# A change to a kernel

A Trainium2 kernel in raw Bass. Each change is traced through the code before it is run; then its result is given, and at the end why.

## The inputs

From the reference program:

~~~python
D_MODEL = 1024
BATCH = 1
SEQ = 128
DEPTH = 2
DEC_BATCH = 1
DEC_SEQ = 256
PAST_LEN = 128
GRID_W = 64
N_MIXERS = 2
N_HYENA_LAYERS = (DEPTH + 1) // 2
N_ATTN_LAYERS = DEPTH // 2
SHORT_CONV = 3
FILTER_HIDDEN = 64
N_BANDS = 16
POS_EMB_DIM = 1 + 2 * N_BANDS
DECAY_TARGET = 1e-2
FAST_DECAY_PCT = 0.3
SLOW_DECAY_PCT = 1.5
N_HEADS = 16
HEAD_DIM = D_MODEL // N_HEADS
WIN_ROWS = 8
WIN_COLS = 16
Q_BLOCK = 128
N_GROUPS = 4
EXPERTS_PER_GROUP = 4
N_EXPERTS = N_GROUPS * EXPERTS_PER_GROUP
TOP_K = 2
D_EXPERT = 512
DEEPNORM_ALPHA = (2 * DEPTH) ** 0.25
DEEPNORM_BETA = (8 * DEPTH) ** -0.25
LN_EPS = 1e-5
kernel_name = 'hybrid_hyena_natten_hmoe_diffusion_step'
~~~

The reference program's inputs, by name, type and shape:

~~~text
x_prompt: float32 [1, 128, 1024]
x_sample: float32 [1, 256, 1024]
cache_k: float32 [1, 1, 16, 128, 64]
cache_v: float32 [1, 1, 16, 128, 64]
c: float32 [1, 1024]
c_ctx: float32 [1024]
w_ada: float32 [2, 1024, 6144]
b_ada: float32 [2, 6144]
ln_g: float32 [2, 2, 1024]
ln_b: float32 [2, 2, 1024]
hy_w_in: float32 [1, 1024, 3072]
hy_b_in: float32 [1, 3072]
hy_conv_w: float32 [1, 3, 3072]
hy_conv_b: float32 [1, 3072]
hy_f_w1: float32 [1, 33, 64]
hy_f_b1: float32 [1, 64]
hy_f_w2: float32 [1, 64, 64]
hy_f_b2: float32 [1, 64]
hy_f_w3: float32 [1, 64, 2048]
hy_f_freq: float32 [1, 64]
hy_decay: float32 [1, 2048]
hy_d: float32 [1, 1024]
hy_w_out: float32 [1, 1024, 1024]
hy_b_out: float32 [1, 1024]
na_w_qkv: float32 [1, 1024, 3072]
na_b_qkv: float32 [1, 3072]
na_rpb: float32 [1, 16, 15, 31]
na_w_out: float32 [1, 1024, 1024]
na_b_out: float32 [1, 1024]
moe_w_group: float32 [2, 1024, 4]
moe_b_group: float32 [2, 4]
moe_w_expert: float32 [2, 1024, 16]
moe_b_expert: float32 [2, 16]
moe_w_up: float32 [2, 16, 1024, 1024]
moe_w_down: float32 [2, 16, 512, 1024]
~~~

## The kernel

This version passes the check below. Parts that the changes do not touch are left out, as marked.

~~~python
import math
from contextlib import ExitStack
import numpy as np
import concourse.bass as bass
from concourse import mybir
D = 1024
KT = D // 128
PROMPT, SAMPLE = 128, 256
TOK = PROMPT + SAMPLE
TT = TOK // 128
COND = [0, 1, 1]
DEPTH = 2
HEADS, DH = 16, 64
# ... lines 14 to 24 left out
ALPHA = (2 * DEPTH) ** 0.25
LN_EPS = 1e-5
PAD = TOK + 3
SEQ_AT = [(0, PROMPT, 1), (PROMPT, TOK, PROMPT + 2)]
# ... lines 29 to 52 stand in the diff
    return min(2 * n + 2, 2 * count - 1)
V_ADA, V_CC, V_CS, V_BQK = 0, 96, 104, 112
V_BIN, V_CW, V_CB = 128, 152, 224
DFT_COLS = 2560
# ... lines 57 to 59 left out
def shape_constants():
# ... lines 61 to 67 left out
    cp, sp = tables(PROMPT)
    dft = np.concatenate([tiles(cs), tiles(ss), tiles(cs.T / SAMPLE), tiles(ss.T / SAMPLE),
                          cp, sp, cp.T / PROMPT, sp.T / PROMPT], axis=1).astype(np.float32)
# ... lines 71 to 95 left out
def build(nc, A, y_prompt, y_sample, new_k, new_v):
# ... lines 97 to 101 left out
    with ctx:
        origin = (nc.sbuf_base + 31) // 32 * 32
        def at(name, shape, offset, dt=f32):
            return nc.alloc_sbuf_tensor_at(name, shape, dt, offset=origin + offset)
        RA = RING * 16384
        RX0 = RA + 12288 + 12384
        RTOK = RX0 + 12384
        RK = RTOK + 12288
        RM = RK + 24576
# ... lines 111 to 125 left out
        gath = at("gath", [128, 2, TT, D], RA)
# ... lines 127 to 142 left out
        rows = at("rows", [128, 3, D], RK)
# ... lines 144 to 146 left out
        dft = at("dft", [128, DFT_COLS], RM)
        tmp = at("tmp", [128, 2, 512], RM + 10240)
# ... lines 149 to 167 left out
        R = at("R", [128, 64], RM + 2112)
# ... lines 169 to 173 left out
        idx = at("idx", [128, 2, TT], RM + 4128, i32)
        pos = at("pos", [128, TT, 16], RM + 4160)
        wk = at("wk", [128, 2, TT], RM + 4352)
        xg = at("xg", [128, KT, SLOT_TOK], RM + 5888)
        sa = at("sa", [128, 4, SLOT_TOK], RM + 9984)
# ... lines 179 to 185 stand in the diff
        ident = at("ident", [128, 128], o); o += 512
        VT = at("VT", [128, 248], o); o += 992
        mod = [at(f"mod{l}", [128, 48, 2], o + 384 * l) for l in range(2)]; o += 768
        scond = at("scond", [128, KT, 2], o); o += 64
        cols = at("cols", [128, 8], o); o += 32
        band = at("band", [128, GRID_W], o); o += 256
# ... lines 192 to 198 stand in the diff
        credit = at("credit", [128, 8], o); o += 32
        assert origin + o <= nc.sbuf_usable_end, (origin + o, nc.sbuf_usable_end)
        ps = [ctx.enter_context(nc.psum_tensor(f"bank{i}", [128, 512], f32)) for i in range(8)]
        slots = nc.dram_tensor("slots", [(MAX_BLOCKS + 2) * SLOT_TOK, D], f32).ap()
        def sem(name):
            return ctx.enter_context(nc.semaphore(name))
        w_loaded = [sem(f"w_loaded{r}") for r in range(RING)]
        expert_done = [sem(f"expert_done{l}") for l in range(DEPTH)]
        group_ready = sem("group_ready")
        evacuated = [sem(f"evacuated{b}") for b in range(8)]
        first_in, x_in, filt_in, rows_in, moe_in, att_in, dft_in = (
            sem(n) for n in ("first_in", "x_in", "filt_in", "rows_in", "moe_in", "att_in", "dft_in"))
        scond_ready, mod_ready, cond_cols = sem("scond_ready"), sem("mod_ready"), sem("cond_cols")
        marg_ready, mh_ready, decay_ready, taps_ready = (
# ... lines 213 to 219 stand in the diff
            sem(n) for n in ("s_ready", "max_ready", "p_ready", "t_ready", "pt_ready", "pv_done", "o_evac", "bm_ready"))
        kv_out = sem("kv_out")
        zero_ready, zeros_out = sem("zero_ready"), sem("zeros_out")
        all_stored = sem("all_stored")
        blocks_done = sem("blocks_done")
        y_out = sem("y_out")
        moe_sems = []
# ... lines 227 to 233 stand in the diff
        def wait_weights(eng, i):
            eng.wait_ge(w_loaded[i % RING], 16 * (i // RING + 1))
        def wait_group(eng, g):
            eng.wait_ge(group_ready, g + 1)
        def wait_evacuated(eng, g):
            eng.wait_ge(evacuated[g % 8], g // 8 + 1)
        def wait_all_evacuated(eng, end):
            for g in range(end - 8, end):
                wait_evacuated(eng, g)
# ... lines 243 to 256 stand in the diff
            def wait_slot_free(i):
                j = i - RING
                if j < 0:
                    return
                for l in range(DEPTH):
                    m = W_AT[f"moe{l}"]
                    if m <= j < m + MOE_W:
                        sp.wait_ge(expert_done[l], (j - m) // 3 + 1)
                        return
                sp.wait_ge(group_ready, last_group(j) + 1)
            def load(i, src, k):
                wait_slot_free(i)
                sp.dma_start(w_view(i, k, 4096 // k), src.rearrange("(k p) n -> p k n", p=128)
                             ).then_inc(w_loaded[i % RING], 16)
            def experts(l):
                up, down = A["moe_w_up"][l], A["moe_w_down"][l]
                first = W_AT[f"moe{l}"]
                def piece(i, src, k, n, value):
                    sp.dma_start(w_view(i, k, n), src.rearrange("o (k p) n -> p (o k) n", p=128)
                                 ).then_inc(w_loaded[i % RING], 16)
                def expert(e, i0, free):
                    for c in range(3):
                        free(c)
                        src = (up[bass.ds(e, 1), :, c * FE:(c + 1) * FE] if c < 2 else down[bass.ds(e, 1), :, :])
                        piece(i0 + c, src, 8 if c < 2 else 4, 512 if c < 2 else 1024, None)
                for e in range(2):
                    expert(e, first + 3 * e, lambda c, e=e: wait_slot_free(first + 3 * e + c))
                with sp.Fori(1, EXPERTS // 2) as p:
                    for half in range(2):
                        expert(2 * p + half, first + 3 * half,
                               lambda c, half=half: sp.wait_ge(expert_done[l], 2 * p + half - 1) if c == 0 else None)
            sp.wait_ge(first_in, 128)
            for s in range(ADA_W):
                load(W_AT["ada0"] + s, A["w_ada"][0][:, s * 512:(s + 1) * 512], 8)
            for s in range(IN_W):
# ... lines 292 to 309 stand in the diff
                return pool.dma_start(dst, bass.AP(src.tensor, src.offset, [[0, 128], [1, n]]))
            pool.dma_start(feat[:], A["k_feat"]).then_inc(filt_in, 16)
# ... lines 312 to 318 left out
            pool.dma_start(dft[:], A["k_dft"]).then_inc(dft_in, 16)
            pool.dma_start(band[:], A["k_band"]).then_inc(dft_in, 16)
            pool.dma_start(tmp[0:1, :, :].rearrange("p a n -> p (a n)"), A["hy_d"]).then_inc(dft_in, 16)
            nc.gpsimd.memset(gate[:, 0, :], 0.0).then_inc(zero_ready, 1)
            pool.wait_ge(zero_ready, 1)
            pool.wait_ge(mod_ready, 1)
            pool.dma_start(slots.rearrange("(a p) d -> p a d", p=128),
                           gate[:, 0, :].unsqueeze(1).to_broadcast([128, (MAX_BLOCKS + 2) * SLOT_TOK // 128, D])
                           ).then_inc(zeros_out, 16)
            def load_rows(l, which, bias):
                if bias is not None:
                    row_to_all(rows[:, 0, :], bias, D).then_inc(rows_in, 16)
                row_to_all(rows[:, 1, :], A["ln_g"][l, which], D).then_inc(rows_in, 16)
# ... lines 332 to 338 stand in the diff
                row_to_all(br[:, 4:20], A["moe_b_expert"][l], 16).then_inc(moe_in, 16)
                pool.dma_start(mc[:], A["k_moe"]).then_inc(moe_in, 16)
# ... lines 341 to 344 left out
                for k in range(2):
                    for t in range(TT):
                        nc.gpsimd.indirect_dma_start(
                            out=slots[:, :], out_offset=bass.IndirectOffsetOnAxis(ap=idx[:, k, t:t + 1], axis=0),
                            in_=tok[:, t, :], in_offset=None).then_inc(S["slots_filled"], 16)
# ... lines 350 to 364 stand in the diff
                pool.dma_start(rpb[i * GRID_W:(i + 1) * GRID_W, :, :],
                               bass.AP(src.tensor, first, [[1, GRID_W], [RPB_H, HEADS], [1, RPB_WIN]])).then_inc(att_in, 16)
# ... lines 367 to 373 left out
            for n in range(2 * HEADS):
# ... lines 375 to 378 left out
                nc.gpsimd.tensor_tensor(
                    bm[:, n % 4, :].rearrange("p (r c) -> p r c", c=GRID_W),
                    bass.AP(win.tensor, win.offset, [list(win.ap[0]), [-RPB_C, ROWS], [-1, GRID_W]]),
                    band[:].unsqueeze(1).to_broadcast([128, ROWS, GRID_W]), ALU.add).then_inc(bm_ready, 1)
# ... lines 383 to 387 left out
        def _(pe):
            def bank(g):
                if g >= 8:
                    wait_evacuated(pe, g - 8)
                return ps[g % 8]
            def mm(out, lhsT, rhs, first=True, last=True):
                return nc.tensor.matmul(out, lhsT, rhs, start=first, stop=last)
            def ada(l, seg):
# ... lines 396 to 402 stand in the diff
                        for k in range(KT):
                            last = mm(out[0:2, :], scond[:, k, :], w[:, k, :], k == 0, k == KT - 1)
                        last.then_inc(group_ready, 1)
                    if n >= 1:
                        out = bank(G_AT[name] + ada_col(n - 1, count))
# ... lines 408 to 414 stand in the diff
                for c in range(2):
                    for h in range(2):
                        g = G_AT[name] + 2 * c + h
                        out = bank(g)
# ... lines 419 to 422 left out
            def transpose_tiles(name, src, count):
                for j in range(count):
                    out = bank(G_AT[name] + j)
# ... lines 426 to 428 left out
            def to_tokens(name, src):
                for t in range(TT):
                    for h in range(2):
                        out = bank(G_AT[name] + 2 * t + h)
# ... lines 433 to 443 left out
            mm(bank(G_AT["mlp"])[0:FH, 0:TOK], fw1[:], feat[:]).then_inc(group_ready, 1)
            pe.wait_ge(mh_ready, 1)
            mm(bank(G_AT["mlp"] + 1)[0:FH, 0:TOK], fw2[:], mh1[:]).then_inc(group_ready, 1)
# ... lines 447 to 479 left out
            for s in range(IN_W):
# ... lines 481 to 483 left out
                for f in range(4):
                    out = bank(G_AT["in"] + 4 * s + f)
# ... lines 486 to 489 left out
            to_tokens("ut", lambda j, t: uT[:, j, TILE_AT[t]:TILE_AT[t] + 128])
            wait_all_evacuated(pe, G_AT["dft"])
            spectrum("dft", tok, tok)
            pe.wait_ge(Y_ready, 6)
            for j in range(KT):
                out = bank(G_AT["inv"] + j)
                js = slice(j * 128, (j + 1) * 128)
# ... lines 497 to 501 left out
                        last = mm(out[:, 128:TOK], Y[:, 1 + q, r, js], (Ci, Si)[r][:, q, :], n == 0, n == 3)
                        n += 1
# ... lines 504 to 515 stand in the diff
            def moe(l):
                S = moe_sems[l]
# ... lines 518 to 524 stand in the diff
                out = bank(G_AT[f"logit{l}"])
                for t in range(TT):
# ... lines 527 to 529 left out
                if l == 0:
                    ada(1, 1)
                pe.wait_ge(M_ready, l + 1)
                out = bank(G_AT[f"rank{l}"])
# ... lines 534 to 539 left out
                    last = mm(out[:, 48:64], ones, Msel[:, u, :], u == 0, u == TT - 1)
                last.then_inc(group_ready, 1)
# ... lines 542 to 548 stand in the diff
                    for k in range(KT):
                        last = nc.tensor.transpose(ps[(0, 5)[k // 4]][:, (k % 4) * 128:(k % 4 + 1) * 128],
# ... lines 551 to 554 left out
                with pe.Fori(0, EXPERTS // 2) as p:
                    for half in range(2):
                        i0 = first + 3 * half
                        nb = pe.value_load(NBi[0:1, bass.ds(2 * p + half, 1)], min_val=1, max_val=MAX_NB)
                        base = pe.value_load(NBi[0:1, bass.ds(2 * p + half + 16, 1)], min_val=0, max_val=MAX_BLOCKS)
# ... lines 560 to 562 left out
                        wa, wb, wd = w_view(i0, 8, 512), w_view(i0 + 1, 8, 512), w_view(i0 + 2, 4, 1024)
# ... lines 564 to 579 left out
                                last.then_inc(S[f"y{h}_ready"], 1)
                        mm(ps[7][:, 0:2], ident[:], ident[:, 0:2]).then_inc(expert_done[l], 1)
# ... lines 582 to 590 stand in the diff
                i = W_AT["qkv"] + s
                wait_weights(pe, i)
                w = w_view(i, 8, 512)
                for f in range(4):
                    out = bank(G_AT["qk"] + 4 * s + f)
# ... lines 596 to 598 left out
            for h in range(2):
                i = W_AT["qkv"] + 4 + h
                wait_weights(pe, i)
                w = w_view(i, 8, 512)
                for t in range(TT):
                    out = bank(G_AT["v"] + TT * h + t)
# ... lines 605 to 639 left out
            def weigh(u):
# ... lines 641 to 646 left out
                hs = slice(h * DH, (h + 1) * DH)
# ... lines 648 to 663 left out
            wait_all_evacuated(pe, G_AT["out1"])
# ... lines 665 to 667 left out
        def _(act):
# ... lines 669 to 681 left out
            def ada(l, seg, from_=0, to=ADA_W + 1):
                name, first, count = ADA_SEG[l][seg]
                for n in range(from_, min(to, count + 1)):
# ... lines 685 to 691 stand in the diff
                        f = 4 * (first + n - 1)
                        wait_group(act, g)
                        nc.scalar.activation(mod[l][:, f:f + 4, :].rearrange("p f c -> p (f c)"), ps[g % 8][:, 0:8],
                                             ACT.Copy).then_inc(evacuated[g % 8], 1)
            ada(0, 0)
# ... lines 697 to 701 left out
            for t in range(TT):
                nc.scalar.activation(decay[:, t, :], dabs[:], ACT.Exp, scale=cols[:, t:t + 1]).then_inc(decay_ready, 1)
            act.wait_ge(taps_ready, 1)
            for n in range(12):
# ... lines 706 to 708 left out
                nc.scalar.activation(K[:, q, r, h * 512:(h + 1) * 512], ps[g % 8][:, :], ACT.Copy).then_inc(evacuated[g % 8], 1)
            def modulate_odd(name, l, shift, scale):
                for j in range(1, KT, 2):
                    g = G_AT[name] + j
                    wait_group(act, g)
                    for c, (a, b) in enumerate(((0, PROMPT), (PROMPT, TOK))):
                        last = nc.scalar.activation(hT[:, j, a:b], ps[g % 8][:, a:b], ACT.Identity,
                                                    bias=mod[l][:, shift + j, c:c + 1], scale=mod[l][:, scale + j, c:c + 1])
                    last.then_inc(evacuated[g % 8], 1)
# ... lines 718 to 720 left out
            for n in range(24):
# ... lines 722 to 725 left out
                for a, b, at_ in SEQ_AT:
                    last = nc.scalar.activation(zt[:, n % 2, at_:at_ + b - a], ps[g % 8][:, a:b], ACT.Identity,
                                                bias=VT[:, V_BIN + n:V_BIN + n + 1])
                last.then_inc(evacuated[g % 8], 1)
            act.wait_ge(z_used, 24)
            act.wait_ge(u_ready, 1)
            for n in range(6):
                g = G_AT["ut"] + n
# ... lines 734 to 749 stand in the diff
                act.wait_ge(ex_ready, l + 1)
                nc.scalar.activation(ex[:], ex[:], ACT.Exp).then_inc(ex_done, 1)
                for n in range(6):
                    g = G_AT[f"tok{l}"] + n
                    wait_group(act, g)
                    nc.scalar.activation(tok[:, n // 2, (n % 2) * 512:(n % 2 + 1) * 512], ps[g % 8][:, :], ACT.Copy
                                         ).then_inc(evacuated[g % 8], 1)
                if l == 0:
                    ada(1, 2)
                act.wait_ge(S["flip_ready"], 1)
                nc.scalar.activation(xg[:, 4:8, :].rearrange("p k s -> p (k s)"), ps[5][:, :], ACT.Copy).then_inc(S["xg_ready"], 1)
# ... lines 761 to 763 left out
                with act.Fori(0, total) as b:
# ... lines 765 to 768 left out
                    nc.scalar.activation(xg[:, 4:8, :].rearrange("p k s -> p (k s)"), ps[5][:, :], ACT.Copy).then_inc(S["xg_ready"], 1)
                    act.dma_start(xraw[:], slots[bass.ds(b * SLOT_TOK + 2 * SLOT_TOK, SLOT_TOK), :]).then_inc(S["xraw_in"], 16)
                    act.wait_ge(S["y1_ready"], b + 1)
                    act.wait_ge(S["y_stored"], b * 16 + 16)
                    nc.scalar.activation(ysb[:, 512:1024], ps[4][0:SLOT_TOK, :], ACT.Copy).then_inc(S["ysb1_ready"], 1)
                    act.wait_ge(S["ysb0_ready"], b + 1)
                    act.wait_ge(S["ysb1_ready"], b + 1)
                    act.dma_start(slots[bass.ds(b * SLOT_TOK, SLOT_TOK), :], ysb[:]).then_inc(S["y_stored"], 16)
                nc.scalar.activation(credit[:, 3:4], ident[:, 0:1], ACT.Copy).then_inc(blocks_done, 1)
# ... lines 778 to 784 stand in the diff
            for j in range(KT):
                g = G_AT["qk"] + KT + j
                wait_group(act, g)
                nc.scalar.activation(kT[:, j, :], ps[g % 8][:, 0:TOK], ACT.Identity,
                                     bias=VT[:, V_BQK + KT + j:V_BQK + KT + j + 1]).then_inc(evacuated[g % 8], 1)
# ... lines 790 to 793 left out
            for h in range(2):
                g = G_AT["kout"] + h
                wait_group(act, g)
                nc.scalar.activation(kctxT[:, 4 * h:4 * h + 4, :].rearrange("p j t -> p (j t)"), ps[g % 8][:, :], ACT.Copy
                                     ).then_inc(evacuated[g % 8], 1)
            for h in range(2):
                g = G_AT["kctx"] + h
                wait_group(act, g)
                nc.scalar.activation(kst[:, h * 512:(h + 1) * 512], ps[g % 8][:, :], ACT.Copy).then_inc(evacuated[g % 8], 1)
# ... lines 803 to 814 left out
            def flipped(u):
# ... lines 816 to 819 left out
                nc.scalar.activation(PT[:, u % 2, 0:n], ps[3 + u % 2][:, 0:n], ACT.Copy).then_inc(pt_ready, 1)
# ... lines 821 to 828 left out
        def _(dve):
            v = nc.vector
            steps = [0]
            def link(ins):
                steps[0] += 1
                ins.then_inc(dve_step, 1)
                dve.wait_ge(dve_step, steps[0])
            for g, n in ((0, 128), (1, 120)):
                wait_group(dve, g)
                last = v.tensor_copy(VT[:, 128 * g:128 * g + n], ps[g][:, 0:n])
                last.then_inc(evacuated[g], 1)
# ... lines 840 to 843 left out
            def ada(l):
                name, _, count = ADA_SEG[l][-1]
                wait_all_evacuated(dve, G_AT[name] + 2 * count)
                link(v.tensor_tensor(mod[l][:], mod[l][:], VT[:, V_ADA + 48 * l:V_ADA + 48 * l + 48].unsqueeze(2
                                     ).to_broadcast([128, 48, 2]), ALU.add))
                link(v.tensor_scalar_add(mod[l][:, 8:16, :], mod[l][:, 8:16, :], 1.0))
                v.tensor_scalar_add(mod[l][:, 32:40, :], mod[l][:, 32:40, :], 1.0).then_inc(mod_ready, 1)
                dve.wait_ge(mod_ready, l + 1)
            dve.wait_ge(filt_in, 144)
            v.scalar_tensor_tensor(out=dabs[:], in0=dabs[:], scalar=-1.0, in1=dabs[:], op0=ALU.mult, op1=ALU.max).then_inc(dabs_ready, 1)
# ... lines 854 to 859 left out
            for n in range(2):
                g = G_AT["mlp"] + n
                wait_group(dve, g)
                v.tensor_scalar(marg[:], ps[g % 8][0:FH, 0:TOK], fcol[:, n:n + 1], fcol[:, 2:3], ALU.add, ALU.mult
                                ).then_inc(evacuated[g % 8], 1)
# ... lines 865 to 870 left out
            for t in range(TT):
                dve.wait_ge(decay_ready, t + 1)
                for h in range(2):
                    hs = slice(h * 512, (h + 1) * 512)
                    g = G_AT["filt"] + 4 * t + 2 * h
                    for d in range(2):
                        wait_group(dve, g + d)
                        v.tensor_tensor(ftmp[:, d, :], ps[(g + d) % 8][:, :],
                                        decay[:, t, d * D + h * 512:d * D + (h + 1) * 512], ALU.mult
                                        ).then_inc(evacuated[(g + d) % 8], 1)
# ... lines 881 to 888 left out
            v.tensor_tensor(hsum[0:1, 1, :], hsum[0:1, 1, :], skip, ALU.add).then_inc(taps_ready, 1)
            dve.wait_ge(taps_ready, 1)
            def gates(name):
                for n in range(4):
                    g = G_AT[name] + n
                    wait_group(dve, g)
                    v.tensor_copy(gate[:, n // 2, (n % 2) * 512:(n % 2 + 1) * 512], ps[g % 8][:, :]).then_inc(evacuated[g % 8], 1)
            def modulate_even(name, l, shift, scale):
                for j in range(0, KT, 2):
# ... lines 898 to 902 left out
                    last.then_inc(evacuated[g % 8], 1)
# ... lines 904 to 909 left out
            for n in range(24):
# ... lines 911 to 914 left out
                W = PAD - 2
# ... lines 916 to 919 left out
                dst = (x0T[:, j, 1:1 + W], uT[:, j, 1:1 + W], a[:, 1:1 + W])[part]
                v.scalar_tensor_tensor(out=dst, in0=z[:, 2:2 + W], scalar=tap[2], in1=a[:, 1:1 + W],
                                       op0=ALU.mult, op1=ALU.add).then_inc(z_used, 1)
                dve.wait_ge(z_used, n + 1)
                if part == 2:
                    ins = v.tensor_tensor(uT[:, j, 1:1 + W], uT[:, j, 1:1 + W], a[:, 1:1 + W], ALU.mult)
                    if j == KT - 1:
                        ins.then_inc(u_ready, 1)
                    else:
                        link(ins)
            for n in range(6):
                q, h = divmod(n, 2)
                hs = slice(h * 512, (h + 1) * 512)
                gc = G_AT["dft"] + 2 * n
# ... lines 934 to 936 left out
                link(v.tensor_tensor(Y[:, q, 0, hs], uc[:, :], K[:, q, 0, hs], ALU.mult))
                v.tensor_tensor(Y[:, q, 1, hs], uc[:, :], K[:, q, 1, hs], ALU.mult).then_inc(evacuated[gc % 8], 1)
                link(v.tensor_tensor(tmp[:, 0, :], us[:, :], K[:, q, 1, hs], ALU.mult))
                v.tensor_tensor(tmp[:, 1, :], us[:, :], K[:, q, 0, hs], ALU.mult).then_inc(evacuated[(gc + 1) % 8], 1)
                wait_evacuated(dve, gc)
                wait_evacuated(dve, gc + 1)
                link(v.tensor_tensor(Y[:, q, 0, hs], Y[:, q, 0, hs], tmp[:, 0, :], ALU.subtract))
                v.tensor_tensor(Y[:, q, 1, hs], Y[:, q, 1, hs], tmp[:, 1, :], ALU.add).then_inc(Y_ready, 1)
                dve.wait_ge(Y_ready, n + 1)
            for j in range(KT):
                g = G_AT["inv"] + j
                wait_group(dve, g)
# ... lines 949 to 987 stand in the diff
                link(v.reduce_max(mx[:, 7, :], sc4[:], AX))
                link(v.tensor_tensor(dst, sc4[:], mx[:, 7, :].unsqueeze(2).to_broadcast([128, TT, 4]), ALU.is_equal))
            def moe(l):
# ... lines 991 to 996 left out
                v.tensor_tensor(Lg[:], ps[g % 8][:, 0:60].rearrange("p (t n) -> p t n", t=TT),
                                br[:].unsqueeze(1).to_broadcast([128, TT, 20]), ALU.add).then_inc(evacuated[g % 8], 1)
# ... lines 999 to 1003 left out
                link(v.tensor_tensor(pick, Lg[:, :, 4:20].rearrange("p t (g j) -> p t g j", g=4),
                                     ohg[:].unsqueeze(3).to_broadcast([128, TT, 4, 4]), ALU.mult))
                link(v.tensor_reduce(esel[:], pick.rearrange("p t g j -> p t j g"), AX, ALU.add))
# ... lines 1007 to 1015 left out
                v.tensor_tensor(Msel[:], M1[:], M2[:], ALU.add).then_inc(M_ready, 1)
# ... lines 1017 to 1019 left out
                v.tensor_tensor(ex[:, 12:15], mx[:, 2, :], mx[:, 1, :], ALU.subtract).then_inc(ex_ready, 1)
                g = G_AT[f"rank{l}"]
                wait_group(dve, g)
                v.tensor_copy(R[:], ps[g % 8][:, 0:64]).then_inc(evacuated[g % 8], 1)
# ... lines 1024 to 1042 left out
                v.tensor_copy(idx[:], idxf[:]).then_inc(idx_ready, 1)
                dve.wait_ge(ex_done, l + 1)
                link(v.tensor_reduce(mx[:, 3, :], ex[:, 0:12].rearrange("p (t g) -> p t g", t=TT), AX, ALU.add))
                link(v.tensor_scalar_add(mx[:, 4, :], ex[:, 12:15], 1.0))
                link(v.tensor_tensor(mx[:, 3, :], mx[:, 3, :], mx[:, 4, :], ALU.mult))
                link(v.reciprocal(wk[:, 0, :], mx[:, 3, :]))
                link(v.tensor_tensor(wk[:, 1, :], wk[:, 0, :], ex[:, 12:15], ALU.mult))
                v.memset(credit[:, 2:3], 0.0).then_inc(S["y_stored"], 16)
# ... lines 1051 to 1055 left out
                with dve.Fori(0, total) as b:
                    dve.wait_ge(S["b_ready"], b + 1)
                    dve.wait_ge(S["sa_ready"], b + 1)
                    v.tensor_tensor(he[:].rearrange("p f s -> p (f s)"), sa[:].rearrange("p f s -> p (f s)"),
                                    ps[2][:, 0:4 * SLOT_TOK], ALU.mult).then_inc(S["he_ready"], 1)
                    flipped(b + 2)
                    dve.wait_ge(S["y0_ready"], b + 1)
# ... lines 1063 to 1086 stand in the diff
                g = G_AT["qk"] + j
                wait_group(dve, g)
                v.tensor_scalar(qT[:, j, :], ps[g % 8][:, 0:TOK], VT[:, V_BQK + j:V_BQK + j + 1], DH ** -0.5,
                                ALU.add, ALU.mult).then_inc(evacuated[g % 8], 1)
            dve.wait_ge(att_in, 80)
            for n in range(6):
                g = G_AT["v"] + n
                h, t = divmod(n, TT)
                hs = slice(h * 512, (h + 1) * 512)
                wait_group(dve, g)
                v.tensor_tensor(tok[:, t, hs], ps[g % 8][:, :], bv[:, hs], ALU.add).then_inc(evacuated[g % 8], 1)
            units = TT * HEADS
            def maximum(u):
# ... lines 1100 to 1102 left out
                if u >= HEADS:
                    m = u - HEADS
                    dve.wait_ge(bm_ready, m + 1)
                    link(v.tensor_tensor(s[:, 0:256], s[:, 0:256], bm[:, m % 4, :], ALU.add))
                    n = 384
                v.reduce_max(nmax[:, u:u + 1], s[:, 0:n], AX, negate=True).then_inc(max_ready, 1)
            def heads_out(o):
                dve.wait_ge(p_ready, 8 * o + 8)
                link(v.reciprocal(rden[:, 8 * o:8 * o + 8], den[:, 8 * o:8 * o + 8]))
                dve.wait_ge(pv_done, 8 * o + 8)
                t, h = divmod(o, 2)
                v.tensor_tensor(otok[:, t, h * 512:(h + 1) * 512].rearrange("p (h d) -> p h d", d=DH),
                                ps[5 + o % 3][:, :].rearrange("p (h d) -> p h d", d=DH),
                                rden[:, 8 * o:8 * o + 8].unsqueeze(2).to_broadcast([128, 8, DH]), ALU.mult
# ... lines 1117 to 1122 left out
            for j in range(KT):
                g = G_AT["ot"] + j
# ... lines 1125 to 1131 stand in the diff
        "hy_f_freq", "hy_decay", "hy_d", "hy_w_out", "hy_b_out",
        "na_w_qkv", "na_b_qkv", "na_rpb", "na_w_out", "na_b_out",
        "moe_w_group", "moe_b_group", "moe_w_expert", "moe_b_expert", "moe_w_up", "moe_w_down"]
_OUTS = [("y_prompt", (1, PROMPT, D)), ("y_sample", (1, SAMPLE, D)),
         ("new_k", (1, 1, HEADS, PROMPT, DH)), ("new_v", (1, 1, HEADS, PROMPT, DH))]
def kernel(**inputs):
# ... lines 1138 to 1148 left out
    return tuple(r.results[0][f"out_{n}"] for n, _ in _OUTS)
~~~

## The check

Each version is built for the chip and then run in the instruction-level simulator with its race detector on. The run must end, and the outputs must be finite and agree with the reference within bounds. A version can fail by a data race, a semaphore race, a deadlock, NaN or inf, wrong values, a read of memory that it has not written, or a refusal by the build. The simulator fills memory that was never written with NaN and refuses most reads of bytes that still belong to an earlier tile.

## Change 1, to the kernel above

~~~diff
--- before.py
+++ after.py
@@ -29,24 +29,27 @@
 TILE_AT = [1, PROMPT + 2, PROMPT + 2 + 128]
 NEG = -1.0e30
 RING = 6
+ADA_EARLY = 6
 ADA_W, IN_W, OUT_W, QKV_W = 12, 6, 2, 6
 MOE_W = 3 * EXPERTS
 W_AT, W_N = {}, {}
 _at = 0
-for _name, _n in [("ada0", ADA_W), ("in", IN_W), ("out0", OUT_W), ("ada1", ADA_W), ("moe0", MOE_W),
-                  ("qkv", QKV_W), ("out1", OUT_W), ("moe1", MOE_W)]:
+for _name, _n in [("ada0", ADA_W), ("in", IN_W), ("out0", OUT_W), ("ada1", ADA_EARLY), ("moe0", MOE_W),
+                  ("ada1late", ADA_W - ADA_EARLY), ("qkv", QKV_W), ("out1", OUT_W), ("moe1", MOE_W)]:
     W_AT[_name], W_N[_name] = _at, _n
     _at += _n
 G_AT = {}
 _at = 0
 for _name, _n in [("vec", 2), ("ada0", 24), ("mlp", 2), ("filt", 12), ("filtK", 12), ("gm0", 4), ("xm0", 8),
-                  ("in", 24), ("ut", 6), ("dft", 12), ("inv", 8), ("out0", 6), ("ada1a", 12), ("gf0", 4), ("xf0", 8),
-                  ("logit0", 1), ("ada1b", 6), ("rank0", 1), ("tok0", 6), ("ada1c", 6),
+                  ("in", 24), ("ut", 6), ("dft", 12), ("inv", 8), ("out0", 6), ("ada1a", 4), ("gf0", 4), ("xf0", 8),
+                  ("logit0", 1), ("ada1b", 4), ("rank0", 1), ("tok0", 6), ("ada1c", 4), ("ada1d", 12),
                   ("gm1", 4), ("xm1", 8), ("qk", 16), ("v", 6), ("kout", 2), ("kctx", 2),
                   ("ot", 8), ("out1", 6), ("gf1", 4), ("xf1", 8), ("logit1", 1), ("rank1", 1), ("tok1", 6)]:
     G_AT[_name] = _at
     _at += _n
-ADA_SEG = {0: [("ada0", 0, 12)], 1: [("ada1a", 0, 6), ("ada1b", 6, 3), ("ada1c", 9, 3)]}
+ADA_SEG = {0: [("ada0", 0, 12)], 1: [("ada1a", 0, 2), ("ada1b", 2, 2), ("ada1c", 4, 2), ("ada1d", ADA_EARLY, 6)]}
+def ada_piece(l, n):
+    return W_AT["ada1late"] + n - ADA_EARLY if l == 1 and n >= ADA_EARLY else W_AT[f"ada{l}"] + n
 def ada_row(n):
     return 0 if n == 0 else 2 * n - 1
 def ada_col(n, count):
@@ -179,7 +182,7 @@
         he = at("he", [128, 4, SLOT_TOK], RM + 12032)
         xraw = at("xraw", [SLOT_TOK, D], RK + 12288)
         ysb = at("ysb", [SLOT_TOK, D], RK + 16384)
-        arow = at("arow", [2, 2, 512], RA + 12288)
+        arow = [at("arow", [2, 2, 512], RA + 12288), at("arow_late", [2, 2, 512], RX0)]
         o = RS
         x = at("x", [128, TT, D], o); o += 12288
         gate = at("gate", [128, 2, D], o); o += 8192
@@ -192,7 +195,7 @@
         fcol = at("fcol", [FH, 4], o); o += 32
         st = at("st", [128, TT, 2, 6], o); o += 160
         mv = at("mv", [128, TT, 2], o); o += 32
-        sd = at("sd", [128, 2, TT], o); o += 32
+        sd = at("sd", [128, 3, TT], o); o += 64
         nmax = at("nmax", [128, 48], o); o += 192
         den = at("den", [128, 48], o); o += 192
         rden = at("rden", [128, 48], o); o += 192
@@ -213,7 +216,8 @@
             sem(n) for n in ("marg_ready", "mh_ready", "decay_ready", "taps_ready"))
         dabs_ready, guards_ready, z_ready, z_used, u_ready, Y_ready = (
             sem(n) for n in ("dabs_ready", "guards_ready", "z_ready", "z_used", "u_ready", "Y_ready"))
-        var_ready, sd_ready, ln_done, dve_step = sem("var_ready"), sem("sd_ready"), sem("ln_done"), sem("dve_step")
+        var_ready, sd_ready, mean_ready, norm_done, ln_done, dve_step, first_scaled = (
+            sem(n) for n in ("var_ready", "sd_ready", "mean_ready", "norm_done", "ln_done", "dve_step", "first_scaled"))
         ex_ready, ex_done, M_ready, nb_ready, idx_ready = (
             sem(n) for n in ("ex_ready", "ex_done", "M_ready", "nb_ready", "idx_ready"))
         s_ready, max_ready, p_ready, t_ready, pt_ready, pv_done, o_evac, bm_ready = (
@@ -227,7 +231,7 @@
         for l in range(DEPTH):
             moe_sems.append({n: sem(f"{n}{l}") for n in (
                 "slots_filled", "xraw0_in", "xraw_in", "flip_ready", "xg_ready", "a_ready", "sa_ready", "b_ready", "he_ready",
-                "y0_ready", "y1_ready", "ysb0_ready", "ysb1_ready", "y_stored", "rows_back")})
+                "y0_ready", "y1_ready", "ysb0_ready", "ysb1_ready", "y_stored", "rows_back0_", "rows_back1_", "rows_back2_")})
         block = ctx.enter_context(nc.Block())
         def w_view(i, k, n):
             return ring[i % RING][:, :].rearrange("p (k n) -> p k n", k=k)
@@ -243,14 +247,16 @@
         @block.sync
         def _(sp):
             def last_group(j):
-                for name, group, groups in (("ada0", "ada0", 1), ("in", "in", 4), ("out0", "out0", TT),
-                                            ("ada1", "ada1", 1), ("qkv", "qk", 4), ("out1", "out1", TT)):
+                for l in range(DEPTH):
+                    for seg, first, count in ADA_SEG[l]:
+                        for n in range(count):
+                            if ada_piece(l, first + n) == j:
+                                return G_AT[seg] + ada_row(n)
+                    if 0 <= j - W_AT[f"out{l}"] < OUT_W:
+                        return G_AT[f"out{l}"] + OUT_W * (TT - 1) + j - W_AT[f"out{l}"]
+                for name, group, groups in (("in", "in", 4), ("qkv", "qk", 4)):
                     s = j - W_AT[name]
                     if 0 <= s < W_N[name]:
-                        if name[:3] == "ada":
-                            for seg, at0, count in ADA_SEG[int(name[3])]:
-                                if at0 <= s < at0 + count:
-                                    return G_AT[seg] + ada_row(s - at0)
                         if name == "qkv" and s >= 4:
                             return G_AT["v"] + TT * (s - 4) + TT - 1
                         return G_AT[group] + groups * s + groups - 1
@@ -292,18 +298,21 @@
                 load(W_AT["in"] + s, A["hy_w_in"][0][:, s * 512:(s + 1) * 512], 8)
             for s in range(OUT_W):
                 load(W_AT["out0"] + s, A["hy_w_out"][0][:, s * 512:(s + 1) * 512], 8)
-            for s in range(ADA_W):
-                load(W_AT["ada1"] + s, A["w_ada"][1][:, s * 512:(s + 1) * 512], 8)
+            for s in range(ADA_EARLY):
+                load(ada_piece(1, s), A["w_ada"][1][:, s * 512:(s + 1) * 512], 8)
             experts(0)
+            for s in range(ADA_EARLY, ADA_W):
+                load(ada_piece(1, s), A["w_ada"][1][:, s * 512:(s + 1) * 512], 8)
             for s in range(QKV_W):
                 load(W_AT["qkv"] + s, A["na_w_qkv"][0][:, s * 512:(s + 1) * 512], 8)
             for s in range(OUT_W):
                 load(W_AT["out1"] + s, A["na_w_out"][0][:, s * 512:(s + 1) * 512], 8)
             experts(1)
-            sp.wait_ge(ln_done, 4)
-            sp.dma_start(y_prompt[0], x[:, 0, :]).then_inc(y_out, 16)
-            sp.dma_start(y_sample[0].rearrange("(t p) d -> p t d", p=128), x[:, 1:3, :]).then_inc(y_out, 16)
-            sp.wait_ge(y_out, 32)
+            for t in range(TT):
+                sp.wait_ge(ln_done, 3 * TT + t + 1)
+                dst = y_prompt[0] if t == 0 else y_sample[0, (t - 1) * 128:t * 128, :]
+                sp.dma_start(dst, x[:, t, :]).then_inc(y_out, 16)
+            sp.wait_ge(y_out, 48)
         @block.gpsimd
         def _(pool):
             def row_to_all(dst, src, n):
@@ -332,7 +341,7 @@
                 row_to_all(rows[:, 2, :], A["ln_b"][l, which], D).then_inc(rows_in, 16)
             def moe_side(l):
                 S = moe_sems[l]
-                pool.wait_ge(ln_done, 2 * l + 1)
+                pool.wait_ge(ln_done, TT * (2 * l + 1))
                 pool.dma_start(wr[:, :, 0:4], A["moe_w_group"][l].rearrange("(k p) n -> p k n", p=128)).then_inc(moe_in, 16)
                 pool.dma_start(wr[:, :, 4:20], A["moe_w_expert"][l].rearrange("(k p) n -> p k n", p=128)).then_inc(moe_in, 16)
                 row_to_all(br[:, 0:4], A["moe_b_group"][l], 4).then_inc(moe_in, 16)
@@ -350,15 +359,15 @@
                 pool.wait_ge(S["slots_filled"], 96)
                 pool.dma_start(xraw[:], slots[0:SLOT_TOK, :]).then_inc(S["xraw0_in"], 16)
                 pool.wait_ge(all_stored, l + 1)
-                for k in range(2):
-                    for t in range(TT):
+                for t in range(TT):
+                    for k in range(2):
                         nc.gpsimd.indirect_dma_start(
                             out=gath[:, k, t, :], out_offset=None, in_=slots[:, :],
-                            in_offset=bass.IndirectOffsetOnAxis(ap=idx[:, k, t:t + 1], axis=0)).then_inc(S["rows_back"], 16)
+                            in_offset=bass.IndirectOffsetOnAxis(ap=idx[:, k, t:t + 1], axis=0)).then_inc(S[f"rows_back{t}_"], 16)
             pool.wait_ge(Y_ready, 6)
             load_rows(0, 0, A["hy_b_out"])
             moe_side(0)
-            pool.wait_ge(ln_done, 2)
+            pool.wait_ge(ln_done, TT * 2)
             for i in range(2):
                 src = A["na_rpb_rev"]
                 first = RPB_H - (WIN_ROWS - 3) * RPB_C - WIN_COLS - (RPB_WIN - 1) + i * RPB_C
@@ -396,7 +405,7 @@
                 name, first, count = ADA_SEG[l][seg]
                 for n in range(count + 1):
                     if n < count:
-                        i = W_AT[f"ada{l}"] + first + n
+                        i = ada_piece(l, first + n)
                         out = bank(G_AT[name] + ada_row(n))
                         wait_weights(pe, i)
                         w = w_view(i, 8, 512)
@@ -408,7 +417,7 @@
                         wait_evacuated(pe, G_AT[name] + ada_row(n - 1))
                         for f in range(4):
                             last = nc.tensor.transpose(out[:, 2 * f:2 * f + 2],
-                                                       arow[:, (first + n - 1) % 2, f * 128:(f + 1) * 128],
+                                                       arow[seg // 3][:, (first + n - 1) % 2, f * 128:(f + 1) * 128],
                                                        ident[0:2, 0:2])
                         last.then_inc(group_ready, 1)
             def gates(name, l, first_col):
@@ -504,12 +513,12 @@
                 last.then_inc(group_ready, 1)
             wait_all_evacuated(pe, G_AT["out0"])
             def project_out(l, src):
-                for h in range(2):
-                    i = W_AT[f"out{l}"] + h
-                    wait_weights(pe, i)
-                    w = w_view(i, 8, 512)
-                    for t in range(TT):
-                        out = bank(G_AT[f"out{l}"] + TT * h + t)
+                for t in range(TT):
+                    for h in range(OUT_W):
+                        i = W_AT[f"out{l}"] + h
+                        wait_weights(pe, i)
+                        w = w_view(i, 8, 512)
+                        out = bank(G_AT[f"out{l}"] + OUT_W * t + h)
                         for k in range(KT):
                             last = mm(out[:, :], src[:, k, t * 128:(t + 1) * 128], w[:, k, :], k == 0, k == KT - 1)
                         last.then_inc(group_ready, 1)
@@ -518,7 +527,7 @@
                 if l == 0:
                     ada(1, 0)
                 gates(f"gf{l}", l, 40)
-                pe.wait_ge(ln_done, 2 * l + 1)
+                pe.wait_ge(ln_done, TT * (2 * l + 1))
                 transpose_tiles(f"xf{l}", x, KT)
                 wait_all_evacuated(pe, G_AT[f"logit{l}"])
                 pe.wait_ge(moe_in, 80 * (l + 1))
@@ -542,7 +551,7 @@
                 to_tokens(f"tok{l}", lambda j, t: hT[:, j, t * 128:(t + 1) * 128])
                 if l == 0:
                     ada(1, 2)
-                wait_all_evacuated(pe, G_AT["ada1c"] + 6 if l == 0 else G_AT["tok1"] + 6)
+                wait_all_evacuated(pe, G_AT["ada1c"] + 4 if l == 0 else G_AT["tok1"] + 6)
                 pe.wait_ge(nb_ready, l + 1)
                 first = W_AT[f"moe{l}"]
                 def flip_block():
@@ -582,9 +591,10 @@
                 pe.wait_ge(blocks_done, 2 * l + 2)
             project_out(0, yT)
             moe(0)
+            ada(1, 3)
             pe.wait_ge(mod_ready, 2)
             gates("gm1", 1, 16)
-            pe.wait_ge(ln_done, 2)
+            pe.wait_ge(ln_done, TT * 2)
             transpose_tiles("xm1", x, KT)
             wait_all_evacuated(pe, G_AT["qk"])
             for s in range(4):
@@ -685,7 +695,7 @@
                     if n < count:
                         g = G_AT[name] + ada_row(n)
                         wait_group(act, g)
-                        nc.scalar.activation(arow[:, (first + n) % 2, :], ps[g % 8][0:2, :], ACT.Copy
+                        nc.scalar.activation(arow[seg // 3][:, (first + n) % 2, :], ps[g % 8][0:2, :], ACT.Copy
                                              ).then_inc(evacuated[g % 8], 1)
                     if n >= 1:
                         g = G_AT[name] + ada_col(n - 1, count)
@@ -734,16 +744,18 @@
                 wait_group(act, g)
                 nc.scalar.activation(tok[:, n // 2, (n % 2) * 512:(n % 2 + 1) * 512], ps[g % 8][:, :], ACT.Copy
                                      ).then_inc(evacuated[g % 8], 1)
-            def root(n):
-                act.wait_ge(var_ready, n + 1)
-                nc.scalar.activation(sd[:, 0, :], sd[:, 1, :], ACT.Sqrt).then_inc(sd_ready, 1)
+            def normalize(n, t):
+                act.wait_ge(var_ready, TT * n + t + 1)
+                nc.scalar.activation(sd[:, 0, t:t + 1], sd[:, 1, t:t + 1], ACT.Sqrt).then_inc(sd_ready, 1)
+                act.wait_ge(mean_ready, TT * n + t + 1)
+                nc.scalar.activation(x[:, t, :], x[:, t, :], ACT.Identity, bias=sd[:, 2, t:t + 1], scale=sd[:, 0, t:t + 1]
+                                     ).then_inc(norm_done, 1)
             def moe(l):
                 S = moe_sems[l]
+                for t in range(TT):
+                    normalize(2 * l, t)
                 if l == 0:
-                    ada(1, 0, 0, 3)
-                root(2 * l)
-                if l == 0:
-                    ada(1, 0, 3)
+                    ada(1, 0)
                 modulate_odd(f"xf{l}", l, 24, 32)
                 if l == 0:
                     ada(1, 1)
@@ -778,7 +790,21 @@
                 act.wait_ge(S["y_stored"], total * 16 + 16)
                 act.wait_ge(S["xraw_in"], total * 16 + 16)
                 nc.scalar.activation(credit[:, 1:2], ident[:, 0:1], ACT.Copy).then_inc(all_stored, 1)
-                root(2 * l + 1)
+                def scale_first(t):
+                    act.wait_ge(S[f"rows_back{t}_"], 32)
+                    nc.scalar.activation(gath[:, 0, t, :], gath[:, 0, t, :], ACT.Copy, scale=wk[:, 0, t:t + 1]
+                                         ).then_inc(first_scaled, 1)
+                if l == 0:
+                    act.wait_ge(blocks_done, 2)
+                    ada(1, 3, 0, 3)
+                scale_first(0)
+                scale_first(1)
+                normalize(2 * l + 1, 0)
+                scale_first(2)
+                normalize(2 * l + 1, 1)
+                normalize(2 * l + 1, 2)
+                if l == 0:
+                    ada(1, 3, 3)
             moe(0)
             act.wait_ge(mod_ready, 2)
             modulate_odd("xm1", 1, 0, 8)
@@ -949,39 +975,45 @@
                 for a, b, at_ in SEQ_AT:
                     last = v.tensor_tensor(yT[:, j, a:b], ps[g % 8][:, a:b], x0T[:, j, at_:at_ + b - a], ALU.mult)
                 last.then_inc(evacuated[g % 8], 1)
-            def layer_norm(n):
+            def statistics(t):
+                for h in range(2):
+                    link(v.bn_stats(st[:, t, h, :], x[:, t, h * 512:(h + 1) * 512]))
+                link(v.bn_aggr(mv[:, t, :], st[:, t, :, :].rearrange("p a b -> p (a b)")))
+                v.tensor_scalar_add(sd[:, 1, t:t + 1], mv[:, t, 1:2], LN_EPS).then_inc(var_ready, 1)
+            def center(n, t):
+                dve.wait_ge(sd_ready, TT * n + t + 1)
+                link(v.reciprocal(sd[:, 0, t:t + 1], sd[:, 0, t:t + 1]))
+                v.tensor_scalar(sd[:, 2, t:t + 1], mv[:, t, 0:1], sd[:, 0, t:t + 1], -1.0, ALU.mult, ALU.mult
+                                ).then_inc(mean_ready, 1)
+            def affine(n, t):
+                dve.wait_ge(norm_done, TT * n + t + 1)
+                link(v.tensor_tensor(x[:, t, :], x[:, t, :], rows[:, 1, :], ALU.mult))
+                v.tensor_tensor(x[:, t, :], x[:, t, :], rows[:, 2, :], ALU.add).then_inc(ln_done, 1)
+            def sum_and_norm(n, add_to_x):
                 for t in range(TT):
-                    for h in range(2):
-                        link(v.bn_stats(st[:, t, h, :], x[:, t, h * 512:(h + 1) * 512]))
-                    link(v.bn_aggr(mv[:, t, :], st[:, t, :, :].rearrange("p a b -> p (a b)")))
-                v.tensor_scalar_add(sd[:, 1, :], mv[:, :, 1], LN_EPS).then_inc(var_ready, 1)
-                dve.wait_ge(sd_ready, n + 1)
-                link(v.reciprocal(sd[:, 0, :], sd[:, 0, :]))
-                for t in range(TT):
-                    link(v.tensor_scalar(x[:, t, :], x[:, t, :], mv[:, t, 0:1], sd[:, 0, t:t + 1], ALU.subtract, ALU.mult))
-                for t in range(TT):
-                    link(v.tensor_tensor(x[:, t, :], x[:, t, :], rows[:, 1, :], ALU.mult))
-                for t in range(TT):
-                    ins = v.tensor_tensor(x[:, t, :], x[:, t, :], rows[:, 2, :], ALU.add)
-                    if t < TT - 1:
-                        link(ins)
-                ins.then_inc(ln_done, 1)
-                dve.wait_ge(ln_done, n + 1)
+                    add_to_x(t)
+                    statistics(t)
+                    if t > 0:
+                        affine(n, t - 1)
+                    center(n, t)
+                affine(n, TT - 1)
+                dve.wait_ge(ln_done, TT * (n + 1))
             def residual(l):
                 dve.wait_ge(rows_in, 80 * l + 48)
                 if l == 0:
                     dve.wait_ge(x_in, 32)
-                for n in range(6):
-                    g = G_AT[f"out{l}"] + n
-                    h, t = divmod(n, TT)
-                    hs = slice(h * 512, (h + 1) * 512)
-                    wait_group(dve, g)
-                    buf = tmp[:, n % 2, :]
-                    v.tensor_tensor(buf, ps[g % 8][:, :], rows[:, 0, hs], ALU.add).then_inc(evacuated[g % 8], 1)
-                    wait_evacuated(dve, g)
-                    link(v.tensor_tensor(buf, buf, gate[:, COND[t], hs], ALU.mult))
-                    link(v.scalar_tensor_tensor(out=x[:, t, hs], in0=x[:, t, hs], scalar=ALPHA, in1=buf,
-                                                op0=ALU.mult, op1=ALU.add))
+                def add_projection(t):
+                    for h in range(OUT_W):
+                        g = G_AT[f"out{l}"] + OUT_W * t + h
+                        hs = slice(h * 512, (h + 1) * 512)
+                        wait_group(dve, g)
+                        buf = tmp[:, h, :]
+                        v.tensor_tensor(buf, ps[g % 8][:, :], rows[:, 0, hs], ALU.add).then_inc(evacuated[g % 8], 1)
+                        wait_evacuated(dve, g)
+                        link(v.tensor_tensor(buf, buf, gate[:, COND[t], hs], ALU.mult))
+                        link(v.scalar_tensor_tensor(out=x[:, t, hs], in0=x[:, t, hs], scalar=ALPHA, in1=buf,
+                                                    op0=ALU.mult, op1=ALU.add))
+                sum_and_norm(2 * l, add_projection)
             def first_of(dst, src, top):
                 link(v.tensor_tensor(sc4[:], src, top.unsqueeze(2).to_broadcast([128, TT, 4]), ALU.is_equal))
                 link(v.tensor_tensor(sc4[:], sc4[:], mc[:, MC_PREF:MC_PREF + 4].unsqueeze(1).to_broadcast([128, TT, 4]), ALU.mult))
@@ -1063,24 +1095,19 @@
                     dve.wait_ge(S["y_stored"], b * 16 + 16)
                     v.tensor_copy(ysb[:, 0:512], ps[3][0:SLOT_TOK, :]).then_inc(S["ysb0_ready"], 1)
                 v.memset(credit[:, 5:6], 0.0).then_inc(blocks_done, 1)
-                if l == 0:
-                    ada(1)
-                dve.wait_ge(S["rows_back"], 96)
-                for t in range(TT):
-                    link(v.tensor_scalar(gath[:, 0, t, :], gath[:, 0, t, :], wk[:, 0, t:t + 1], None, ALU.mult))
-                for t in range(TT):
+                dve.wait_ge(rows_in, 80 * (l + 1))
+                def add_experts(t):
+                    dve.wait_ge(first_scaled, TT * l + t + 1)
+                    dve.wait_ge(S[f"rows_back{t}_"], 32)
                     link(v.scalar_tensor_tensor(out=gath[:, 0, t, :], in0=gath[:, 1, t, :], scalar=wk[:, 1, t:t + 1],
                                                 in1=gath[:, 0, t, :], op0=ALU.mult, op1=ALU.add))
-                for t in range(TT):
                     link(v.tensor_tensor(gath[:, 0, t, :], gath[:, 0, t, :], gate[:, COND[t], :], ALU.mult))
-                for t in range(TT):
                     link(v.scalar_tensor_tensor(out=x[:, t, :], in0=x[:, t, :], scalar=ALPHA, in1=gath[:, 0, t, :],
                                                 op0=ALU.mult, op1=ALU.add))
-                dve.wait_ge(rows_in, 80 * (l + 1))
-                layer_norm(2 * l + 1)
+                sum_and_norm(2 * l + 1, add_experts)
             residual(0)
-            layer_norm(0)
             moe(0)
+            ada(1)
             gates("gm1")
             modulate_even("xm1", 1, 0, 8)
             for j in range(KT):
@@ -1125,7 +1152,6 @@
                 wait_group(dve, g)
                 v.tensor_copy(oT[:, j, :], ps[g % 8][:, 0:TOK]).then_inc(evacuated[g % 8], 1)
             residual(1)
-            layer_norm(2)
             moe(1)
 _INS = ["x_prompt", "x_sample", "cache_k", "cache_v", "c", "c_ctx", "w_ada", "b_ada", "ln_g", "ln_b",
         "hy_w_in", "hy_b_in", "hy_conv_w", "hy_conv_b", "hy_f_w1", "hy_f_b1", "hy_f_w2", "hy_f_b2", "hy_f_w3",
~~~

### Trace

1. The hunks, in order:
   - Tables: `ada1` is cut to 6 pieces, with `ada1late` (6) after `moe0`. Groups become `ada1a/b/c` of 4 each and `ada1d` of 12. `ada_piece` is new.
   - `arow` becomes a pair, the second at `RX0`. `sd` gets a third row and 32 more bytes.
   - Semaphores: `mean_ready`, `norm_done`, `first_scaled`, and three `rows_back{t}_` per layer.
   - SP: `last_group`, load order, per-tile output stores.
   - Pool: `ln_done` thresholds times 3; gathers run t-major.
   - PE: `arow[seg // 3]`, t-major `project_out`, wait at `ada1c + 4`, `ada(1, 3)` after `moe(0)`.
   - ACT: `normalize`, `scale_first`, split late `ada`.
   - DVE: `sum_and_norm`; `ada(1)` after `moe(0)`.

2. Ring. `ada0` is 0..11, `in` 12..17, `out0` 18..19, `ada1` 20..25, `moe0` 26..73 (`EXPERTS` taken as 16, as `N_EXPERTS` in the reference), `ada1late` 74..79, `qkv` 80..85, `out1` 86..87, `moe1` 88. `moe0` used to start at 32; 32 and 26 both give slot 2 mod 6. Piece 26 waits for j=20, `ada1a` row 0. Piece 31 waits for j=25, `ada1c` row 1. Piece 74 has j=68: `expert_done` 42//3+1 = 15. Piece 79 has j=73, which gives 16. Piece 80 has j=74, `ada1d` row 0; piece 85 has j=79, row 5, group offset 9. Each is the last reader of its slot. The PE's weight wait inside the expert loop is left out.

3. Does `last_group` for `out` match the new loop? Piece h is last used at t=2, group 2*2+h. The code returns `OUT_W * (TT - 1) + j - W_AT[...]`, which is 4 or 5. Closed. Both out pieces are needed at t=0, and neither load depends on an out group of its own projection.

4. Group numbering. For count 2: rows 0, 1; columns min(2,3)=2 and min(4,3)=3, four groups. For count 6: rows 0,1,3,5,7,9; columns 2,4,6,8,10,11, twelve groups. The sum 4+4+4+12 equals the old 24, so `gm1` onward keeps its numbers. PE issue order row0, row1, col0, row2, col1 agrees.

5. Banks around the expert loop, which uses `ps[0]` to `ps[5]` and `ps[7]` directly. The PE waits `wait_all_evacuated(pe, G_AT["ada1c"] + 4)`, the end of `ada1c`. Afterwards `pe.wait_ge(blocks_done, 2 * l + 2)` precedes `ada(1, 3)`. Can a late ada matmul meet an ACT or DVE read of an expert bank? Both engines increment `blocks_done` behind their loops, so no.

6. `arow` early: segments 0..2 use `arow[0]` at RA+12288, which lies inside `gath` (24576 bytes from RA). Segment 2 ends before the expert loop, and gathers wait for `all_stored`. Segment 3 uses RX0 = RA+24672, 96 bytes beyond the end of `gath`. No overlap with the gathers.

7. What else may sit at RX0? It is 12384 bytes, the size of a [128, 8, 387] fp32 tensor such as `x0T`, which is last read when `yT` is formed, before `out0`. The remaining aliases are declared in left-out lines. One hazard deserves a question: at `ln_done` 6 Pool begins attention loads, while ACT still runs `ada(1, 3, 3)` into `arow_late`. A load destination at RX0 would race. The printed destinations are `rpb` and others whose offsets are not shown, so nothing printed shows a clash. It stays as the residual risk.

8. Reuse inside `arow_late`: piece n+2 overwrites the half that col n read. ACT waits for row(n+2), which the PE issues after col(n). The Trainium skill states that MATMULs start and complete in program order, and a transpose is a MATMUL. Closed.

9. LayerNorm by hand, n=0. DVE t=0: links on both `bn_stats` and `bn_aggr`, then `var_ready`=1. ACT waits 1, takes the root, `sd_ready`=1. DVE `center` waits 1, links the reciprocal, writes -mean*rstd, `mean_ready`=1. ACT waits 1 and writes x*rstd - mean*rstd, `norm_done`=1. DVE meanwhile adds tile 1, does its statistics (`var_ready`=2), then `affine(0,0)` waits `norm_done` 1. At t=2 it ends with `affine(0,2)` and `ln_done`=3. The final norm n=3 starts from 9. Every threshold fits `TT * n + t + 1`.

10. Same-engine hazards on DVE. The Trainium skill warns that DRAIN does not protect a same-engine read after write. `mv` is linked before `sd[:,1]` and before `center`. The reciprocal is linked before the scalar use. The first affine multiply is linked before the add. `ln_done` is waited in full before x is read again by DVE. Overwriting `sd` rows one norm later follows `sd_ready` and `norm_done`. Closed.

11. Deadlock in the expert tail. ACT: all_stored, `blocks_done` 2, `ada(1, 3, 0, 3)` (row0; row1, col0; row2, col1), scale 0, scale 1, norm 0, scale 2, norms 1 and 2, `ada(1, 3, 3)`. DVE `add_experts(0)` needs scale 0. `center(3 or 1, 0)` needs the root behind scale 1, which needs only gathers. `add_experts(1)` has its scale already. `center` of tile 1 comes behind scale 2, again only gathers. `add_experts(2)` then proceeds. PE blocks on row3's evacuation but DVE needs nothing from it. The late weights need `expert_done` 15 and 16, already given by the finished loop. No cycle.

12. ACT reads `wk`. Who orders it? DVE links the `wk` writes before `v.memset(credit[:, 2:3], 0.0).then_inc(S["y_stored"], 16)`, and ACT has waited on `y_stored` at total*16+16, which needs that increment. Closed. `rows_back{t}_` gets two DMAs of 16, waited only at 32, the full sum, so the skill's warning on partial counts does not bite.

13. `ACT.Copy` with `scale=wk[:, 0, t:t + 1]` is a pointer scale on an SBUF tensor. The skill allows scale as a [128,1] operand and mentions special operand handling for Copy without giving a restriction. Illegality is not shown. `Identity` with pointer bias and scale is already used by `modulate_odd`.

14. `ada(1)` on DVE after `moe(0)` waits for the last eight groups of `ada1d`. These cover all banks, and cumulative counts cover `ada1a..c` too. `mod_ready` 2 is waited by PE and ACT only after their own late ada parts. Closed.

15. `rows` is not reloaded until Pool sees `ln_done` 3, 6 or 9, raised by the third affine add. The `rows_in` wait at 80*(l+1) moved ahead of the first affine. Output stores wait 10, 11, 12 and total 48 on `y_out`. Closed.

16. In t-major `residual`, `tmp[:, h, :]` replaces parity of n; chunk and bank agree with `OUT_W * t + h`. PSUM evacuation counts per bank stay sequential.

17. Weighing: no fault follows from the printed lines. The riskiest new access is `arow_late` at RX0, kept off the gathered rows by RX0 = RA+24672 against an end of RA+24576. What remains is an unseen alias there and the pointer scale with Copy. The forecast is a pass.

Verdict before the run: it passes the check (chance of passing: 81 in 100).

### Result

The version passed the check.

## Why change 1 passed

A near version failed with a data race:

~~~text
RaceCondition: Single-core race (core 0)
WRITE(gath_68) without proper synchronization with prior op WRITE(arow_124) which is Activation instruction #247, but this WRITE is only synchronized with Activation instructions through #246. The current op is SDMA packets on SWDGE queue 0 (qPoolDynamic) engines 0,1,2,3,4,5,6,7,8,9,10,11,12,13,14,15 (#31 on engine 0).
Prior Instruction I-3576 : ACT Activation wait:S[group_ready]>=153 out=[dt.float32@arow_124_set:[[1024, 2], [1, 512]]] in=[dt.float32@bank0_set:[[512, 2], [1, 512]], 0, 1, 0] func=ActivationFunctionType.Copy  update:S[evacuated0]++1
[cut]
~~~

From that version to this one:

~~~diff
--- before.py
+++ after.py
@@ -183,5 +183,5 @@
         xraw = at("xraw", [SLOT_TOK, D], RK + 12288)
         ysb = at("ysb", [SLOT_TOK, D], RK + 16384)
-        arow = at("arow", [2, 2, 512], RA + 12288)
+        arow = [at("arow", [2, 2, 512], RA + 12288), at("arow_late", [2, 2, 512], RX0)]
         o = RS
         x = at("x", [128, TT, D], o); o += 12288
@@ -418,5 +418,5 @@
                         for f in range(4):
                             last = nc.tensor.transpose(out[:, 2 * f:2 * f + 2],
-                                                       arow[:, (first + n - 1) % 2, f * 128:(f + 1) * 128],
+                                                       arow[seg // 3][:, (first + n - 1) % 2, f * 128:(f + 1) * 128],
                                                        ident[0:2, 0:2])
                         last.then_inc(group_ready, 1)
@@ -696,5 +696,5 @@
                         g = G_AT[name] + ada_row(n)
                         wait_group(act, g)
-                        nc.scalar.activation(arow[:, (first + n) % 2, :], ps[g % 8][0:2, :], ACT.Copy
+                        nc.scalar.activation(arow[seg // 3][:, (first + n) % 2, :], ps[g % 8][0:2, :], ACT.Copy
                                              ).then_inc(evacuated[g % 8], 1)
                     if n >= 1:
@@ -796,4 +796,5 @@
                                          ).then_inc(first_scaled, 1)
                 if l == 0:
+                    act.wait_ge(blocks_done, 2)
                     ada(1, 3, 0, 3)
                 scale_first(0)
~~~

The late `ada(1, 3, 0, 3)` on ACT stands after the increment of `all_stored`, and that increment is what frees Pool to issue the gathers into `gath`. Nothing orders the row writes of `ada(1, 3, 0, 3)`, or PE's transposes of those rows, against the gathers, so their bytes must be disjoint. The row writes of `ada(1, 3, 3)` come after the three `rows_back` waits of `scale_first`, so they are ordered after the gathers.

`gath` occupies 2 x 3 x 4096 = 24576 bytes from `RA`. `arow` at `RA + 12288` is exactly the start of `gath[:, 1, 0, :]`. `arow_late` at `RX0` begins at RA + 24672, 96 bytes past `gath`. `arow[seg // 3]` selects it only for segment 3. Segments 0 to 2 keep the old address, and ACT and PE finish with it before the expert loop.

The near version kept one `arow`. It also lacked `act.wait_ge(blocks_done, 2)`, but that wait stands behind the `all_stored` increment and does not order the copy against the gathers. Its message names this pair: a gather's write against I-3576, whose `group_ready` wait is 153. `ada1d` starts at group 152, so I-3576 is the copy of its row 0. The gather is synchronized with Activation only through #246, likely the `all_stored` increment, and the copy is #247. In the kernel before the change all of `ada1` ran before the expert blocks, so `all_stored` came after every use of `arow`.

The rule, writes to the same bytes must be ordered, comes from the message; the addresses come from the code.

On a chip. No chip run of this version is shown, and a pass in the simulator leaves that open.

The trace in hindsight. The forecast was right. Step 6 decided it: it placed the old `arow` inside `gath`, RX0 at RA + 24672 and the end of `gath` at RA + 24576, and all three recount correctly. Step 17 named the same access as the riskiest. 

Step 7 could not see every tensor aliased at RX0 nor every attention load destination; the pass shows no clash there in the simulator. The pass also settles the build's acceptance of `ACT.Copy` with a pointer scale, open in step 13. Step 2 rested on `EXPERTS` being 16 and on a left-out weight wait.

To carry over. When work that uses an aliased scratch buffer is moved past the increment that frees its region, compare its byte range with the tensor whose DMA that increment releases. If they overlap, the moved work needs other bytes or an ordering.
